# A change to a kernel

A Trainium2 kernel in raw Bass. Each change is traced through the code before it is run; then its result is given, and at the end why.

## The inputs

From the reference program:

~~~python
D_MODEL = 1024
BATCH = 1
SEQ = 1024
DEPTH = 1
PLE_DIM = 256
D_POOL = D_MODEL // 2
POOL_WINDOWS = (2, 4, 8, 16)
N_POOL_GROUPS = len(POOL_WINDOWS)
POOL_GROUP_DIM = D_POOL // N_POOL_GROUPS
SB_HEADS = 8
SB_HEAD_DIM = 64
D_SB = SB_HEADS * SB_HEAD_DIM
Q_BLOCK = 128
D_FF = ((8 * D_MODEL // 3 + 255) // 256) * 256
D_IN = D_POOL + 3 * D_SB + 2 * D_MODEL
RMS_EPS = 1e-6
ML_H = 4
ML_HD = D_MODEL // 8
ML_W = ML_H * ML_HD
ML_CONV = 4
ML_CHUNK = 64
ATT_H = 8
ATT_KV = 2
ATT_HD = 64
ATT_W = ATT_H * ATT_HD
WINDOW = 128
ATT_BLOCK = WINDOW
ROPE_THETA = 10000.0
MIX_W = ML_W + ATT_W
IN_COLS = 4 * ML_W + 2 * ML_H + ATT_W + 2 * ATT_KV * ATT_HD
D_FF_2 = 2816
FFN_CONV = 3
N_MOD = 6
_drawn_inputs = setup_inputs
def setup_inputs(seed=0):
    out = dict(first_inputs(seed))
    for name, value in second_inputs(seed + 1).items():
        if name != "x":
            out[name + "_2"] = value
    return out
def setup_inputs(seed=0):
    import zlib
    import numpy as np
    out = dict(_drawn_inputs(seed))
    spreads = {}
    factors = {'norm_mix': 4.479,
     'pool_scale': 6.354,
     'norm_ffn': 4.471,
     'norm_ple': 200.0,
     'norm_final': 2.759,
     'pre_mix_g_2': 3.991,
     'ml_conv_b_2': 64.0,
     'ml_i_b_2': 200.0,
     'ml_norm_g_2': 24.983,
     'attn_sinks_2': 51.912,
     'attn_norm_g_2': 15.416,
     'post_mix_g_2': 10.343,
     'pre_ffn_g_2': 2.919,
     'ffn_conv_b_2': 7.697,
     'post_ffn_g_2': 11.192}
    for name, (base, spread) in spreads.items():
        noise = np.random.default_rng([zlib.crc32(name.encode()), seed]).standard_normal(out[name].shape)
        drawn = base * np.exp(spread * noise) if base else spread * noise
        out[name] = __import__('jax').numpy.asarray(drawn.astype(out[name].dtype))
    for name, factor in factors.items():
        out[name] = (out[name] * factor).astype(out[name].dtype)
    return out
~~~

## The kernel

This version passes the check below. Parts that the changes do not touch are left out, as marked.

~~~python
from contextlib import ExitStack
import numpy as np
import concourse.bass as bass
from concourse import mybir
F32 = mybir.dt.float32
F32R = mybir.dt.float32r
BF16 = mybir.dt.bfloat16
ACT = mybir.ActivationFunctionType
ALU = mybir.AluOpType
AX = mybir.AxisListType
P = 128
T = 1024
D = 1024
KD = D // P
NB = T // P
HALF = 512
NH = T // HALF
# ... lines 18 to 22 left out
D_FF = 2816
KF = D_FF // P
# ... lines 25 to 27 left out
FFN_CONV = 3
# ... lines 29 to 32 left out
    at = 0
# ... lines 34 to 48 left out
def constants():
# ... lines 50 to 57 left out
    half = AT_DIM // 2
# ... lines 59 to 62 left out
    late = np.concatenate([
# ... lines 64 to 74 left out
SHARED = {name: place for place, names in {
# ... lines 76 to 97 left out
    "rotated": ("rot_sin", "q_at", "k_both"),
# ... lines 99 to 112 stand in the diff
    def __init__(self, nc, stack, known):
        self.nc, self.stack, self.known = nc, stack, known
        self.sems, self.value = {}, {}
        self.at = {}
# ... lines 117 to 122 left out
    def of(self, name, key, by=1):
        place, sem = self.sem(name)
        self.value[place] += by
        assert (name, key) not in self.at, (name, key)
        self.at[name, key] = self.value[place]
        return sem, by
# ... lines 129 to 131 left out
    def wait_ge(self, name, key):
        place, sem = self.signals.sem(name)
        known = self.signals.known
        value = known[name, key] if known else 1
        if self.past.get(place, 0) < value:
            self.past[place] = value
            self.engine.wait_ge(sem, value)
    def own(self, name):
        place, sem = self.signals.sem(name)
        value = self.signals.value[place]
        if self.past.get(place, 0) < value:
            self.past[place] = value
            self.engine.wait_ge(sem, value)
# ... lines 145 to 151 left out
        before, self.emptied[i] = self.emptied[i], emptied
# ... lines 153 to 160 left out
KH = KD // 2
# ... lines 162 to 180 stand in the diff
PRODUCTS = range(7)
PAIR_OF = {"a": "gu", "b": "gu2"}
PLAIN = 2
# ... lines 184 to 211 left out
    for _, at in FFN_PAIRS:
# ... lines 213 to 226 left out
    for at in range(PLAIN):
        units.append(("w_gate2", io["w_up_b"][at]))
        units.append(("w_up2", io["w_up_b"][KF + at]))
    for _, at in FFN_PAIRS[PLAIN:]:
# ... lines 231 to 236 left out
        for g, par, before in ((1, 0, False), (1, 0, True), (1, 1, False), (1, 1, True), (0, 0, False), (0, 1, False)):
# ... lines 238 to 240 left out
CHUNKS = mixing_chunks()
PER_PAIR = len(CHUNKS) // 4
QUADS = [CHUNKS[i][:4] for i in range(0, len(CHUNKS), 4)]
SUMS = [(j, par, g) for j, par, g, before in QUADS if g == 0 or before]
def chunk_where(fits):
    return max(i for i, (j, par, g, before, _, first, _) in enumerate(CHUNKS) if fits(j, par, g, first // 4))
def quad_where(fits):
    return max(q for q, (j, par, g, _) in enumerate(QUADS) if fits(j, par, g))
# ... lines 249 to 251 left out
def two_blocks(nc, io, known=None):
    with ExitStack() as ctx:
        S = Signals(nc, ctx, known)
# ... lines 255 to 261 left out
        def sb_in(scope, name, shape, dt=F32):
            return scope.enter_context(nc.sbuf_tensor(name, shape, dt))
# ... lines 264 to 269 left out
        mod = sb("mod", [P, 6 * KD])
        gain = sb("gain", [P, 4 * KD])
        final_gain = sb("final_gain", [P, 4, KD])
        eps_col = sb("eps_col", [P, 2])
        w_raw = sb("w_raw", [P, 2, 1024])
        w_hi = sb("w_hi", [P, 2, 1024], F32R)
# ... lines 276 to 283 stand in the diff
        h_lo = sb("h_lo", [P, KD, T], F32R)
# ... lines 285 to 291 left out
        raw = ExitStack()
# ... lines 293 to 322 left out
        x1 = sb_in(resident, "x_block1", [P, KD, T])
        ff1 = ExitStack()
        form_hi_mem = sb_in(ff1, "form_hi", [P, 3, KH, HALF], F32R)
        with ExitStack() as downs:
            x_ring_a = sb_in(downs, "x_ring_a", [P, 4, HALF])
            keep_x_a = sb_in(downs, "keep_x_a", [P, KB, HALF])
            x_hi_a = sb_in(downs, "x_hi_a", [P, 4, HALF], F32R)
            x_lo_a = sb_in(downs, "x_lo_a", [P, 4, HALF], F32R)
# ... lines 331 to 337 stand in the diff
        ple = ExitStack()
        p_hi = sb_in(ple, "p_hi", [P, 2, T], F32R)
        p_lo = sb_in(ple, "p_lo", [P, 2, T], F32R)
# ... lines 341 to 366 left out
        at = ExitStack()
# ... lines 368 to 370 left out
        with ExitStack() as turned:
            late = sb_in(turned, "late_consts", [P, 3 * P])
# ... lines 373 to 442 left out
        def vec(name, i=0, n=1):
            return vecs[:, VEC[name] + i:VEC[name] + i + n]
        def half_of(n):
            return slice(n * HALF, (n + 1) * HALF)
# ... lines 447 to 459 left out
        def h_form(mem, of, j, k):
            low = KH if j in (UP_HIGH, DIFF_4) else 0
# ... lines 462 to 466 left out
        def form_hi(j, k, of="a"):
# ... lines 468 to 472 left out
        def form_lo(j, k, of="a"):
# ... lines 474 to 478 left out
        def two_rows(q, late=0):
# ... lines 480 to 484 left out
        def w_slot(mem, slot, of="a"):
            return mem[:, (slot // 2) ^ lead[of], half_of(slot % 2)]
        def w_source(j, of="a"):
# ... lines 488 to 495 left out
        def up_banks(i):
            first = 6 - 3 * (i % 2)
            return psum[:, first:first + 2, :].rearrange("p a b -> p (a b)")
# ... lines 499 to 512 stand in the diff
            return keep[:, kt, :] if m in X_KEPT + (M_1,) else ring[:, u % 4, :]
# ... lines 514 to 524 left out
        def down_full(of, u):
            p, kt = divmod(u, KB)
            return "full", (("dn", of, p, 3) if kt == KB - 1 else ("dn", of, "unit", u))
        def down_bank(p, mi):
# ... lines 529 to 536 stand in the diff
                if p == 5:
                    return [(p, mi) for mi in range(4)] if kt == 2 else []
# ... lines 539 to 546 stand in the diff
        at_end = {
            "first": [("inv", ("a", 1, "square")), ("inv_v", ("a", 1)), ("sum", ("a", 1)), ("row_v", ("a", 5))],
            "attn": [("y", len(SUMS) - 1), ("weight_lo", LAST), ("mixed", len(QUADS) - 1)],
        }
        def tensor(e):
# ... lines 552 to 563 left out
            def project(use, n, rhs, emptied, blocks=range(KD), beside=0, row_read=None):
# ... lines 565 to 568 left out
                for at, b in enumerate(blocks):
                    high, low = w_hi[:, i, block_of(b)], w_lo[:, i, block_of(b)]
# ... lines 571 to 607 left out
            def halved(use, n, half, rhs, blocks=range(KD)):
                i, cols = n % 2, half_of(half)
                for at, b in enumerate(blocks):
                    high, low = w_hi[:, i, block_of(b)], w_lo[:, i, block_of(b)]
# ... lines 612 to 910 left out
            def gate_first(m):
                if m % 4 == 0:
                    n = take("w_pp")
                    for mi in range(4):
                        rhs_p = [(p_hi[:, k, :], p_lo[:, k, :], (("p_hi", k), ("p_lo", k))) for k in range(2)]
                        for _ in project(("pp", m + mi), n, rhs_p, (("emb", m + mi),), (2 * mi, 2 * mi + 1)):
                            pass
            rhs_ple = h_rhs("ple")
# ... lines 919 to 926 stand in the diff
# ... lines 927 to 1325 left out
        def scalar(e):
# ... lines 1327 to 1600 left out
            def part(i, name, at):
                e.copy(parts[:, at, :], gu_bank(i, {"low": UP_LOW, "two": SUM_2, "four": SUM_1}[name])).then_inc(
# ... lines 1603 to 1609 stand in the diff
# ... lines 1610 to 1617 left out
            for _, i in FFN_PAIRS:
# ... lines 1619 to 1661 left out
                else:
                    down_unit("a", 0)
# ... lines 1664 to 1680 stand in the diff
                if u == 15:
# ... lines 1682 to 1709 stand in the diff
                    unit()
                    for mi in range(4):
                        w.wait_ge("full", ("pp", m + mi))
                        if m > 0:
# ... lines 1714 to 1720 stand in the diff
                    e.activation(root_c, square_c, ACT.Ln, bias=eps_col[:, 0:1], scale=1.0).then_inc(*S.of("final_inv", "ln"))
                    w.own("inv")
                    e.activation(root_c, root_c, ACT.Exp, bias=0.0, scale=-0.5).then_inc(*S.of("final_inv", "exp"))
                    w.own("inv")
                    e.activation(half_c, root_c, ACT.Square, bias=0.0, scale=0.5 ** 0.5).then_inc(*S.of("final_inv", "square"))
# ... lines 1726 to 2238 left out
        def vector(e):
# ... lines 2240 to 2250 left out
            def add_square(stage, k, row, t):
                w.wait_ge("square", (stage, k))
                if stage != "a":
                    w.wait_ge(*added(stage, k - 1))
                elif k == 1:
                    w.wait_ge("square", (stage, 0))
                else:
                    w.own("row_v")
                e.tensor_tensor(row, row, t, ALU.add).then_inc(*S.of("row_v", (stage, k)))
# ... lines 2260 to 2480 left out
                e.tensor_tensor(mod[:, cols], pairs.whole(("mod", q))[:, 0:KH], vec("b_ada", q * KH, KH),
                                ALU.add).then_inc(*S.of("mod", q))
# ... lines 2483 to 2542 left out
            def weight_high_sum(i, of="a"):
                w.wait_ge("w_lo", (PAIR_OF[of], i, UP_HIGH))
                w.own("w_sum")
                e.tensor_tensor(w_source(DIFF_4, of), w_source(UP_HIGH, of), w_source(SUM_2, of),
                                ALU.subtract).then_inc(*S.of("w_sum", (of, i, DIFF_4)))
# ... lines 2548 to 2556 left out
            def form_two(k):
                low, late_low, late_high = x1[:, k, half_of(0)], x1[:, KH + k, half_of(0)], x1[:, KH + k, half_of(1)]
# ... lines 2559 to 2616 left out
            def gate_up(i, half):
                s = tmp[:, i % 2, half_of(half)]
                w.own("gate_scaled")
                w.wait_ge("full", ("gu", i, DIFF_4 if half else UP_HIGH))
                e.tensor_tensor(s, s, gu_bank(i, DIFF_4 if half else UP_HIGH), ALU.mult).then_inc(*S.of("up", (i, half)))
# ... lines 2622 to 2647 stand in the diff
                        made = e.tensor_tensor(raw if m == M_7 else kept, kept, raw, ALU.subtract)
                    else:
                        made = e.tensor_tensor(kept, raw, kept, ALU.subtract)
                    made.then_inc(*S.of("dn_sum", (of, "x", u)))
            def down_low(of, u):
                _, _, x_hi, x_lo = down_x(of)
                w.wait_ge("dn_xh", (of, u))
# ... lines 2655 to 2673 stand in the diff
                if i == 0:
# ... lines 2675 to 2680 stand in the diff
                    for k in range(KH):
                        form_low(DIFF_4, k, x1[:, KH + k, half_of(1)], vec("norm_ffn", KH + k))
# ... lines 2683 to 2698 left out
                if i == KF - 1:
                    w.wait_ge("w_lo", ("gu", i, SUM_1))
                    down_low("a", 1)
                w.wait_ge("silu", (i, 0))
# ... lines 2703 to 2757 stand in the diff
                    inverse("ple", norm_row, tmp[:, 0, :])
                    w.wait_ge("final_inv", "square")
                    e.scalar_tensor_tensor(out=half_c, in0=square_c, scalar=EPS, in1=half_c, op0=ALU.add,
                                           op1=ALU.mult).then_inc(*S.of("final_gain", "half"))
                    w.own("final_gain")
                    e.scalar_tensor_tensor(out=root_c, in0=half_c, scalar=1.5, in1=root_c, op0=ALU.subtract,
                                           op1=ALU.mult, reverse0=True).then_inc(*S.of("final_gain", "root"))
# ... lines 2765 to 2778 left out
                e.tensor_tensor(x1[:, m, :], x1[:, m, :], s, ALU.add).then_inc(*S.of("x1", ("ple", m)))
# ... lines 2780 to 2806 left out
                e.tensor_tensor(x1[:, m, cols], x1[:, m, cols], s, ALU.add).then_inc(*S.of("x1", ("ple", m, half)))
# ... lines 2808 to 3161 left out
                e.scalar_tensor_tensor(out=x_mid[:, m, :], in0=x_mid[:, m, :], scalar=vec("norm_final", m),
                                       in1=plain_back[:, :], op0=ALU.mult, op1=ALU.mult).then_inc(*S.of("x_final", m))
# ... lines 3164 to 3197 left out
            def tap_rest(i, n, source):
                s = tmp[:, (i + n) % 2, :]
                w.wait_ge("tap_first", (i, n))
                for q in (1, 0):
                    late = FFN_CONV - 1 - q
                    w.own("tap")
                    made = e.scalar_tensor_tensor(out=s[:, late:T], in0=source[:, 0:T - late],
                                                  scalar=vec("ffn_conv_w", 2 * KF * q + KF * n + i), in1=s[:, late:T],
                                                  op0=ALU.mult, op1=ALU.add)
                    made.then_inc(*S.of(*(("tap", ("ffn_conv", i, n)) if q else ("ffn_conv", (i, n)))))
                    yield
            def whole_rest(i, n, source):
                for _ in tap_rest(i, n, source):
                    pass
# ... lines 3212 to 3216 left out
            def back_form_low(j, q):
                w.wait_ge("form_hi", ("b", j, q))
                low = back_form(back_lo_mem, h_lo, j, q)
                source = y[:, two_rows(q), half_of(0)] if j == SUM_1 else back_form(back_raw, None, j, q)
# ... lines 3221 to 3246 left out
            def back_sum(i):
                w.wait_ge("part", ("b", i, "low"))
                w.wait_ge("full", ("gu2", i, SUM_2))
                out = gu_bank(i, SUM_2)
                e.tensor_tensor(out, out, back_parts[:, 0, :], ALU.add).then_inc(*S.of("b_sum", ("b", i)))
            def back_gate_read(i, half):
                w.wait_ge("part", ("b", i, "four" if half else "two"))
                w.wait_ge("full", ("gu2", i, DIFF_3 if half else GATE_HIGH))
                w.own("ffn_conv")
# ... lines 3256 to 3262 stand in the diff
                if m == M_2:
                    w.wait_ge("y_first", ("dn", 0, mi))
                    e.tensor_tensor(low, high, made, ALU.add).then_inc(*S.of("y_add", ("dn", p, mi)))
                elif m == M_6:
                    e.tensor_tensor(high, high, made, ALU.add).then_inc(*S.of("y_add", ("dn", p, mi)))
                    w.wait_ge("y_first", ("dn", 2, mi))
# ... lines 3269 to 3299 left out
                    back_form_low(j, q)
# ... lines 3301 to 3309 stand in the diff
                    back_gate_read(i, 1)
                    whole_rest(1, 1, pairs.whole(("up2", 1)))
# ... lines 3312 to 3319 left out
                back_gate_read(i, 0)
# ... lines 3321 to 3327 stand in the diff
                w.wait_ge("inv", ("ffn2", half, "square"))
# ... lines 3329 to 3364 left out
        def gpsimd(e):
# ... lines 3366 to 3380 left out
            def add_square(stage, k, row, t):
                w.wait_ge("square", (stage, k))
                w.wait_ge(*(("square", (stage, 0)) if k == 1 else added(stage, k - 1)))
                e.tensor_tensor(row, row, t, ALU.add).then_inc(*S.of("row_g", (stage, k)))
# ... lines 3385 to 3407 left out
            for i in range(len(CHUNKS)):
# ... lines 3409 to 3415 left out
                kept = beta[i % 4][:, 0:width]
# ... lines 3417 to 3474 left out
            for _, i in FFN_PAIRS:
# ... lines 3476 to 3478 left out
                        gate_low(KH - 1)
# ... lines 3480 to 3496 stand in the diff
                    unit()
# ... lines 3498 to 3506 left out
            def rotate(s):
                w.wait_ge("full", ("rot", s))
                w.wait_ge("in_rope", 0)
                raw = rope_in[s % 2][:, :]
# ... lines 3511 to 3653 left out
        def sync(e):
# ... lines 3655 to 3702 left out
            def raw_emptied(i, row):
# ... lines 3704 to 3708 left out
                else:
                    w.wait_ge("w_lo", ("gu", i - 1, DIFF_3))
                    w.wait_ge("w_lo", ("gu", i - 1, GATE_HIGH))
            def hidden_out(of, i):
# ... lines 3713 to 3716 left out
                    w.wait_ge("ffn_prod", i)
# ... lines 3718 to 3730 stand in the diff
                late, half = X_BLOCK[m]
                if u >= KB + 4:
                    w.wait_ge(*x_raw_read(of, u - 4))
                else:
                    w.wait_ge("full", (PAIR_OF[of], KF - 1, SUM_2))
                i = KB * late + kt
                w.wait_ge(f"hid_out{i % 2}", (of, i))
                e.dma_start(ring[:, u % 4, :], io["hidden"][i][:, half_of(half)]).then_inc(
                    *S.of(f"in_dx{u % 4}", (of, u), 16))
            def kept_loads(of, part):
                _, keep, _, _ = down_x(of)
                w.wait_ge("full", (PAIR_OF[of], KF - 1, GATE_HIGH if of == "b" and part else DIFF_3))
# ... lines 3743 to 3751 stand in the diff
                if i >= 2:
                    hidden_out("a", i - 2)
                for row in (1, 0) if i > 0 else (0, 1):
# ... lines 3755 to 3761 stand in the diff
            for part in (1, 2):
                kept_loads("a", part)
            hidden_out("a", KF - 1)
            for u in range(4, DOWN_UNITS):
# ... lines 3766 to 3773 stand in the diff
            taken[0], done[0] = ff_end, ff_end
# ... lines 3775 to 3781 stand in the diff
            def park(m):
                w.wait_ge("x1", ("ple", m) if m < 6 else ("ple", m, 1))
                e.dma_start(io["x_park"][m], x1[:, m, :]).then_inc(*S.of(f"parked{m}", "first", 16))
# ... lines 3785 to 3958 left out
            hidden_out("b", KF - 1)
            for u in range(4, DOWN_UNITS):
# ... lines 3961 to 3968 stand in the diff
            for half in range(NH):
# ... lines 3970 to 3988 left out
def layout(a):
# ... lines 3990 to 4016 left out
    for name, key in (("norm_mix", "norm_mix"), ("norm_ffn", "norm_ffn"), ("norm_ple", "norm_ple"),
                      ("norm_final", "norm_final"), ("pool_scale", "pool_scale"), ("pre_mix_g", "pre_mix_g_2"),
                      ("ml_conv_w", "ml_conv_w_2"), ("ml_conv_b", "ml_conv_b_2"), ("ml_norm_g", "ml_norm_g_2"),
                      ("attn_norm_g", "attn_norm_g_2"), ("post_mix_g", "post_mix_g_2"),
                      ("pre_ffn_g", "pre_ffn_g_2"), ("ffn_conv_w", "ffn_conv_w_2"), ("ffn_conv_b", "ffn_conv_b_2"),
                      ("post_ffn_g", "post_ffn_g_2"), ("b_ada", "b_ada_2"), ("c", "c_2")):
# ... lines 4023 to 4026 left out
# ... lines 4027 to 4033 stand in the diff
    for name, v in arrays.items():
        io[name] = nc.dram_tensor(f"in_{name}", v.shape, F32, kind="ExternalInput").ap()
    for name, shape in SCRATCH.items():
        io[name] = nc.dram_tensor(name, shape, F32, kind="Internal").ap()
# ... lines 4038 to 4048 left out
~~~

## The check

Each version is built for the chip and then run in the instruction-level simulator with its race detector on. The run must end, and the outputs must be finite and agree with the reference within bounds. A version can fail by a data race, a semaphore race, a deadlock, NaN or inf, wrong values, a read of memory that it has not written, or a refusal by the build. The simulator fills memory that was never written with NaN and refuses most reads of bytes that still belong to an earlier tile.

## Change 1, to the kernel above

~~~diff
--- before.py
+++ after.py
@@ -99,14 +99,14 @@
     "tap": ("conv_zero", "ffn_zero", "conv", "ffn_conv", "ffn_prod", "early_gated", "h_early"),
     "normed_sum": ("norm_copy", "y_normed", "x_final", "y_add"),
     "normed_sum_g": ("y_normed_g", "x_mid_g", "x_out_g"),
-    "w_sum": ("dn_sum",),
+    "w_sum": ("dn_sum", "ws_sum"),
     "form_hi": ("dn_xh",),
     "form_lo": ("dn_xl",),
     "in_x0": ("in_dw0",), "in_x1": ("in_dw1",), "in_x2": ("in_dw2",), "in_x3": ("in_dw3",),
     "in_x4": ("in_dx0",), "in_x5": ("in_dx1",), "in_x6": ("in_dx2",), "in_x7": ("in_dx3",),
-    "in_ada0": ("in_dk0",), "in_ada1": ("in_dk1",), "in_ada2": ("in_dk2",), "in_rope": ("in_dk3",),
-    "in_d0": ("in_l0",), "in_d1": ("in_l1",), "in_q0": ("in_l2",), "in_q1": ("in_l3",),
-    "in_o0": ("in_l4",), "in_o1": ("in_l5",), "in_gates": ("in_l6",), "in_decay": ("in_l7",),
+    "in_ada0": ("in_dk0",), "in_ada1": ("in_dk1",), "in_ada2": ("in_dk2",),
+    "in_d0": ("in_l0", "in_ws0"), "in_d1": ("in_l1", "in_ws1"), "in_q0": ("in_l2",), "in_q1": ("in_l3",),
+    "in_o0": ("in_l4", "ws_out0"), "in_o1": ("in_l5", "ws_out1"), "in_gates": ("in_l6",), "in_decay": ("in_l7",),
     "parked0": ("hid_out0",), "parked1": ("hid_out1",),
 }.items() for name in names}
 class Signals:
@@ -162,19 +162,23 @@
 FFN_PAIRS = [("pair", i) for i in range(KF)]
 KB = KF // 2
 M_1, M_2, M_3, M_4, M_5, M_6, M_7 = range(1, 8)
-DOWN_ORDER = {"a": (M_1, M_2, M_5, M_6, M_3, M_7, M_4), "b": (M_1, M_2, M_5, M_6, M_7, M_4, M_3)}
+DOWN_ORDER = (M_1, M_2, M_5, M_6, M_7, M_4, M_3)
 DOWN_UNITS = 7 * KB
 DOWN_WEIGHTS = {"a": "w_ffn_down", "b": "w_down_b"}
-W_BLOCK = {M_1: (0, 0), M_2: (0, 1), M_3: (0, 1), M_4: (1, 1), M_5: (1, 1), M_6: (0, 0), M_7: (1, 1)}
+W_BLOCK = {M_1: (0, 0), M_2: (0, 1), M_4: (1, 1)}
+W_SUM = {M_6: 0, M_7: 1, M_3: 2, M_5: 3}
+SUM_TILES = [(of, kt) for of in "ab" for kt in range(KF // 2)]
 X_BLOCK = {M_1: (0, 0), M_2: (1, 0), M_3: (1, 1), M_4: (1, 0), M_5: (0, 1), M_6: (1, 1), M_7: (0, 0)}
-W_KEPT, W_MADE = (M_5, M_6), (M_3, M_7)
+def sum_tiles_beside(i):
+    return [n for n in range(len(SUM_TILES)) if 1 + n * 19 // len(SUM_TILES) == i]
 X_KEPT, X_MADE = (M_5, M_6, M_4), (M_7,)
 TARGETS = {M_1: ((0, 0), (0, 1), (1, 0), (1, 1)), M_2: ((0, 0),), M_3: ((0, 1),), M_4: ((1, 0),),
            M_5: ((0, 1), (1, 1)), M_6: ((0, 1), (1, 0), (1, 1)), M_7: ((1, 0), (1, 1))}
 DOWN_BANKS = ((5, 6, 7, 0), (1, 2, 3, 4))
 KEPT_PARTS = ((0, 4), (4, 8), (8, KB))
+PLE_ROWS = (tuple(range(KD)), tuple(range(KH, KD)) + tuple(range(KH)))
 def down_at(of, u):
-    return DOWN_ORDER[of][u // KB], u % KB
+    return DOWN_ORDER[u // KB], u % KB
 def down_slot(u):
     return (u + 3) % 4
 UP_LOW, SUM_2, DIFF_3, SUM_1, UP_HIGH, GATE_HIGH, DIFF_4 = range(7)
@@ -276,8 +280,6 @@
         w_lo = sb("w_lo", [P, 2, 1024], F32R)
         tmp = sb("tmp_mem", [P, 2, T])
         norm_row = sb("norm_row", [P, T])
-        with ExitStack() as kept:
-            keep_w = sb_in(kept, "keep_w", [P, KB, HALF])
         h_hi = sb("h_hi", [P, KD, T], F32R)
         with ExitStack() as last:
             x_last = sb_in(last, "x_last", [P, KD, T])
@@ -331,7 +333,7 @@
         form_lo_mem = sb_in(ff1, "form_lo", [P, 3, KH, HALF], F32R)
         with ExitStack() as forms:
             form_raw = sb_in(forms, "form_raw", [P, 8, HALF])
-        sb_in(ff1, "before_w_sums", [P, 4, T])
+        sum_raw = [sb_in(ff1, f"sum_raw{i}", [P, 2, T]) for i in range(2)]
         w_sums = sb_in(ff1, "w_sums", [P, 2, HALF])
         parts = sb_in(ff1, "parts", [P, 2, HALF])
         ff1.close()
@@ -499,14 +501,9 @@
         def down_x(of):
             return {"a": (x_ring_a, keep_x_a, x_hi_a, x_lo_a), "b": (x_ring_b, keep_x_b, x_hi_b, x_lo_b)}[of]
         def w_form(of, u):
-            m, kt = down_at(of, u)
-            return keep_w[:, kt, :] if m in W_KEPT else w_slot(w_raw, down_slot(u), of)
-        def w_formed(of, u):
-            m, _ = down_at(of, u)
-            return ("dn_sum", (of, "w", u)) if m in W_KEPT + W_MADE else (f"in_dw{u % 4}", (of, u))
-        def w_raw_read(of, u):
-            m, _ = down_at(of, u)
-            return ("dn_sum", (of, "w", u)) if m in W_KEPT else ("w_lo", ("dn", of, u))
+            return w_slot(w_raw, down_slot(u), of)
+        def sum_part(n, j):
+            return sum_raw[n % 2][:, j // 2, half_of(j % 2)]
         def x_form(of, u):
             m, kt = down_at(of, u)
             ring, keep, _, _ = down_x(of)
@@ -529,8 +526,18 @@
             return bank(DOWN_BANKS[p % 2][mi])
         def down_added(of, p, mi, t=-1):
             if of == "a":
-                return "x1", ("dn", p, mi, TARGETS[DOWN_ORDER[of][p]][t])
+                return "x1", ("dn", p, mi, TARGETS[DOWN_ORDER[p]][t])
             return "y_first" if p in (0, 2) else "y_add", ("dn", p, mi)
+        def ple_made(k, half):
+            t = (k >= KH, half)
+            p = [p for p in range(7) if t in TARGETS[DOWN_ORDER[p]]][-1]
+            return down_added("a", p, k % KH, TARGETS[DOWN_ORDER[p]].index(t))
+        def ple_added(half, at):
+            return ("row_v" if half and at >= KH else "row_g"), ("ple", (half, PLE_ROWS[half][at]))
+        def ple_row_add(e, name, half, at):
+            cols = half_of(half)
+            return e.tensor_tensor(norm_row[:, cols], norm_row[:, cols], tmp[:, (at - 1) % 2, cols],
+                                   ALU.add).then_inc(*S.of(name, ("ple", (half, PLE_ROWS[half][at]))))
         def adds_behind(of, u):
             p, kt = u // KB - 1, u % KB
             if of == "b":
@@ -539,8 +546,9 @@
                 return [(p, kt // 2 - 2)] if p in (1, 3, 4) and kt in (4, 6, 8, 10) else []
             if p < 0 or kt < 4:
                 return []
-            todo = [(p, mi, t) for mi in range(4) for t in range(len(TARGETS[DOWN_ORDER[of][p]]))]
-            return todo[len(todo) * (kt - 4) // 7:len(todo) * (kt - 3) // 7]
+            todo = [(p, mi, t) for mi in range(4) for t in range(len(TARGETS[DOWN_ORDER[p]]))]
+            units_of = 4 if len(todo) == 4 else 7
+            return todo[len(todo) * (kt - 4) // units_of:len(todo) * (kt - 3) // units_of]
         unit_end = {}
         unit_width = [u[1].shape[-1] for u in units]
         LAST = len(CHUNKS) - 1
@@ -919,8 +927,8 @@
             for m in range(6):
                 gate_first(m)
                 if m == 0:
-                    w.wait_ge("row_v", ("ple", 7))
-                    w.wait_ge("row_g", ("ple", (7, 1)))
+                    for half in range(NH):
+                        w.wait_ge(*ple_added(half, KD - 1))
                     sum_partitions("ple", norm_row, (("inv_m", ("ple", 1)),))
                 one("w_pg", ("pg", m), rhs_ple, (("pg", m),))
             ends = [take("w_pg") for _ in range(2)]
@@ -1603,7 +1611,7 @@
                     *S.of("part", (i, name)))
             def down_unit(of, u):
                 _, _, x_hi, _ = down_x(of)
-                w.wait_ge(*w_formed(of, u))
+                w.wait_ge(f"in_dw{u % 4}", (of, u))
                 w.wait_ge(*(down_full(of, u - 4) if u >= 4 else
                             ("full", (PAIR_OF[of], KF - 1, (SUM_1, UP_HIGH, GATE_HIGH, DIFF_4)[u]))))
                 fill(("dn", of, u), down_slot(u), w_form(of, u), of)
@@ -1664,17 +1672,22 @@
                     down_unit("a", 1)
                     gate_silu(i, 0)
             taken[0], done[0] = ff_end, ff_end
-            def ple_high(k, half=None):
-                cols = slice(0, T) if half is None else half_of(half)
-                key = k if half != 1 else (k, 1)
-                e.activation(h_hi[:, k, cols], x1[:, k, cols], ACT.Copy, bias=0.0,
+            def ple_high(k, half):
+                key = (half, k) if half == (k >= KH) else k
+                e.activation(h_hi[:, k, half_of(half)], x1[:, k, half_of(half)], ACT.Copy, bias=0.0,
                              scale=vec("norm_ple", k)).then_inc(*S.of("h_hi", ("ple", key)))
-            def ple_square(k, half=None):
-                cols = slice(0, T) if half is None else half_of(half)
-                key = k if half != 1 else (k, 1)
-                out = norm_row if k == 0 else tmp[:, (k - 1) % 2, :]
+            def ple_square(k, half):
+                at = PLE_ROWS[half].index(k)
+                cols = half_of(half)
+                if at >= 3:
+                    w.wait_ge(*ple_added(half, at - 2))
+                out = norm_row if at == 0 else tmp[:, (at - 1) % 2, :]
                 e.activation(out[:, cols], x1[:, k, cols], ACT.Square, bias=0.0,
-                             scale=1.0).then_inc(*S.of("square", ("ple", key)))
+                             scale=1.0).then_inc(*S.of("square", ("ple", (half, k))))
+            def ple_row(k, half):
+                w.wait_ge(*ple_made(k, half))
+                ple_high(k, half)
+                ple_square(k, half)
             for u in range(2, DOWN_UNITS):
                 p, kt = divmod(u, KB)
                 down_unit("a", u)
@@ -1682,28 +1695,18 @@
                     for k in range(2):
                         w.wait_ge(f"in_p{k}", 0)
                         e.copy(p_hi[:, k, :], p_raw[:, k, :]).then_inc(*S.of("p_hi", k))
-                if p == 6 and kt in (0, 2, 4, 6):
-                    k = kt // 2
-                    w.wait_ge(*down_added("a", 4, k))
-                    w.wait_ge("dn_sum", ("a", "w", 6 * KB - 1))
-                    ple_high(k)
-                    if 0 < k < 3:
-                        w.wait_ge(f"hid_out{k - 1}", ("a", KF - 3 + k))
-                    elif k == 3:
-                        w.wait_ge("row_g", ("ple", k - 2))
-                    ple_square(k)
-            for k in range(KH, KD):
-                w.wait_ge(*down_added("a", 5, k - KH))
-                ple_high(k, 1)
-                w.wait_ge("row_g", ("ple", k - 2) if k < KH + 2 else ("ple", (k - 2, 1)))
-                ple_square(k, 1)
+                if p == 3 and kt in (0, 2, 4, 6):
+                    if kt == 0:
+                        for n in (KF - 2, KF - 1):
+                            w.wait_ge(f"hid_out{n % 2}", ("a", n))
+                    ple_row(kt // 2, 0)
+                elif p == 6 and kt < 4:
+                    ple_row(KH + kt, 1)
+                elif p == 6 and 6 <= kt < 10:
+                    ple_row(KH + kt - 6, 0)
+            for k in range(KH):
+                ple_row(k, 1)
             ahead(1)
-            for k in range(KH, KD):
-                w.wait_ge(*down_added("a", 6, k - KH))
-                ple_high(k, 0)
-                if k >= KH + 2:
-                    w.wait_ge("row_v", ("ple", k - 2))
-                ple_square(k, 0)
             w.wait_ge("gain", "all")
             for m in range(6):
                 if m % 4 == 0:
@@ -1714,7 +1717,7 @@
                             w.wait_ge("pg_emb", m + mi - 4)
                         e.copy(emb[mi][:, :], pairs.whole(("pp", m + mi))).then_inc(*S.of("emb", m + mi))
                 if m == 0:
-                    w.wait_ge("row_v", ("ple", 7))
+                    w.wait_ge(*ple_added(1, KD - 1))
                     inverse("ple", norm_row, tmp[:, 0, :])
                     square_c, root_c, half_c, gain_c = (final_gain[:, i, :] for i in range(4))
                     w.wait_ge("final_gain", "square")
@@ -2622,26 +2625,11 @@
             def down_sums(of, u):
                 ring, keep, _, _ = down_x(of)
                 m, kt = down_at(of, u)
-                raw, kept = w_slot(w_raw, down_slot(u), of), keep_w[:, kt, :]
-                if m in W_KEPT + W_MADE:
-                    w.wait_ge(f"in_dw{u % 4}", (of, u))
-                    if m == M_5:
-                        w.wait_ge("in_dk3", (of, KB - 1))
-                    else:
-                        w.wait_ge("dn_sum", (of, "w", DOWN_ORDER[of].index(M_5 if m == M_6 else M_6) * KB + kt))
-                    if m == M_6:
-                        w.wait_ge("w_lo", ("dn", of, DOWN_ORDER[of].index(M_5) * KB + kt))
-                    if m == M_5:
-                        e.tensor_tensor(kept, kept, raw, ALU.add).then_inc(*S.of("dn_sum", (of, "w", u)))
-                    elif m == M_6:
-                        e.tensor_tensor(kept, kept, raw, ALU.subtract).then_inc(*S.of("dn_sum", (of, "w", u)))
-                    else:
-                        e.tensor_tensor(raw, raw, kept, ALU.subtract).then_inc(*S.of("dn_sum", (of, "w", u)))
                 raw, kept = ring[:, u % 4, :], keep[:, kt, :]
                 if m in X_KEPT + X_MADE:
                     w.wait_ge(f"in_dx{u % 4}", (of, u))
                     if m != M_5:
-                        w.wait_ge("dn_sum", (of, "x", DOWN_ORDER[of].index(M_5 if m == M_6 else M_6) * KB + kt))
+                        w.wait_ge("dn_sum", (of, "x", DOWN_ORDER.index(M_5 if m == M_6 else M_6) * KB + kt))
                     else:
                         w.wait_ge(*x_formed(of, kt))
                     if m == M_7 or m == M_4:
@@ -2655,19 +2643,33 @@
                 e.tensor_tensor(x_lo[:, u % 4, :], x_form(of, u), x_hi[:, u % 4, :].bitcast(F32),
                                 ALU.subtract).then_inc(*S.of("dn_xl", (of, u)))
             def down_add(p, mi, t):
-                m = DOWN_ORDER["a"][p]
+                m = DOWN_ORDER[p]
                 row, half = TARGETS[m][t]
                 out = x1[:, KH * row + mi, half_of(half)]
                 w.wait_ge("full", ("dn", "a", p, mi))
-                before = [q for q in range(p) if TARGETS[m][t] in TARGETS[DOWN_ORDER["a"][q]]]
+                before = [q for q in range(p) if TARGETS[m][t] in TARGETS[DOWN_ORDER[q]]]
                 if before:
                     q = before[-1]
-                    w.wait_ge(*down_added("a", q, mi, TARGETS[DOWN_ORDER["a"][q]].index(TARGETS[m][t])))
+                    w.wait_ge(*down_added("a", q, mi, TARGETS[DOWN_ORDER[q]].index(TARGETS[m][t])))
                 else:
                     w.wait_ge("form_hi", (DIFF_4, KH - 1))
                 e.tensor_tensor(out, out, down_bank(p, mi), ALU.subtract if m == M_4 else ALU.add).then_inc(
                     *S.of("x1", ("dn", p, mi, TARGETS[m][t])))
+            def first_tile_sums(n):
+                low, high, late, high_late = (sum_part(n, j) for j in range(4))
+                w.wait_ge(f"in_ws{n % 2}", (n, 1))
+                e.tensor_tensor(high_late, high, high_late, ALU.add).then_inc(*S.of("ws_sum", (n, M_5)))
+                w.own("ws_sum")
+                e.tensor_tensor(high, low, high, ALU.subtract).then_inc(*S.of("ws_sum", (n, M_7)))
+            def last_tile_sums(n):
+                low, high, late, high_late = (sum_part(n, j) for j in range(4))
+                w.own("ws_sum")
+                e.tensor_tensor(low, high_late, low, ALU.subtract).then_inc(*S.of("ws_sum", (n, M_6)))
+                w.own("ws_sum")
+                e.tensor_tensor(late, late, low, ALU.subtract).then_inc(*S.of("ws_sum", (n, M_3)))
             for _, i in FFN_PAIRS:
+                for n in sum_tiles_beside(i):
+                    first_tile_sums(n)
                 if i >= 2:
                     w.wait_ge(f"hid_out{i % 2}", ("a", i - 2))
                 b_sum(i)
@@ -2675,6 +2677,8 @@
                     for k in range(2, KH):
                         form_low(SUM_1, k, form_raw[:, KH + k, :])
                 weight_high_sum(i)
+                for n in sum_tiles_beside(i):
+                    last_tile_sums(n)
                 if i == 0:
                     add_square("ffn", KD - 1, norm_row[:, :], tmp[:, (KD - 2) % 2, :])
                 if i == 0:
@@ -2703,55 +2707,57 @@
                 gate_norm(i, 0, "gate_scaled")
                 gate_up(i, 0)
                 gate_up(i, 1)
+            def gains():
+                w.own("mod")
+                e.scalar_tensor_tensor(out=gain[:, 0:KD], in0=mod[:, KD:2 * KD], scalar=1.0, in1=vec("pre_mix_g", 0, KD),
+                                       op0=ALU.add, op1=ALU.mult).then_inc(*S.of("gain", 0))
+                w.own("gain")
+                e.tensor_tensor(gain[:, 0:KD], gain[:, 0:KD], vec("norm_final", 0, KD), ALU.mult).then_inc(*S.of("gain", 1))
+                e.tensor_tensor(gain[:, KD:2 * KD], mod[:, 2 * KD:3 * KD], vec("post_mix_g", 0, KD),
+                                ALU.mult).then_inc(*S.of("gain", 2))
+                e.scalar_tensor_tensor(out=gain[:, 2 * KD:3 * KD], in0=mod[:, 4 * KD:5 * KD], scalar=1.0,
+                                       in1=vec("pre_ffn_g", 0, KD), op0=ALU.add, op1=ALU.mult).then_inc(*S.of("gain", 3))
+                e.tensor_tensor(gain[:, 3 * KD:4 * KD], mod[:, 5 * KD:6 * KD], vec("post_ffn_g", 0, KD),
+                                ALU.mult).then_inc(*S.of("gain", "all"))
+                e.tensor_tensor(final_gain[:, 0, :], vec("norm_final", 0, KD), vec("norm_final", 0, KD),
+                                ALU.mult).then_inc(*S.of("final_gain", "square"))
+            def ple_low(k, half):
+                key, cols = (half, k) if half == (k >= KH) else k, half_of(half)
+                w.wait_ge("h_hi", ("ple", key))
+                e.scalar_tensor_tensor(out=h_lo[:, k, cols], in0=x1[:, k, cols], scalar=vec("norm_ple", k),
+                                       in1=h_hi[:, k, cols].bitcast(F32), op0=ALU.mult,
+                                       op1=ALU.subtract).then_inc(*S.of("h_lo", ("ple", key)))
             for u in range(2, DOWN_UNITS):
+                p, kt = divmod(u, KB)
                 if u + 2 < DOWN_UNITS:
                     down_sums("a", u + 2)
                 down_low("a", u)
-                for p, mi, t in adds_behind("a", u):
-                    down_add(p, mi, t)
-                if u == 18:
+                for add in adds_behind("a", u):
+                    down_add(*add)
+                if u == 15:
+                    gains()
+                elif u == 18:
                     for k in range(2):
                         w.wait_ge("p_hi", k)
                         e.tensor_tensor(p_lo[:, k, :], p_raw[:, k, :], p_hi[:, k, :].bitcast(F32),
                                         ALU.subtract).then_inc(*S.of("p_lo", k))
-            w.own("mod")
-            e.scalar_tensor_tensor(out=gain[:, 0:KD], in0=mod[:, KD:2 * KD], scalar=1.0, in1=vec("pre_mix_g", 0, KD),
-                                   op0=ALU.add, op1=ALU.mult).then_inc(*S.of("gain", 0))
-            w.own("gain")
-            e.tensor_tensor(gain[:, 0:KD], gain[:, 0:KD], vec("norm_final", 0, KD), ALU.mult).then_inc(*S.of("gain", 1))
-            e.tensor_tensor(gain[:, KD:2 * KD], mod[:, 2 * KD:3 * KD], vec("post_mix_g", 0, KD),
-                            ALU.mult).then_inc(*S.of("gain", 2))
-            e.scalar_tensor_tensor(out=gain[:, 2 * KD:3 * KD], in0=mod[:, 4 * KD:5 * KD], scalar=1.0,
-                                   in1=vec("pre_ffn_g", 0, KD), op0=ALU.add, op1=ALU.mult).then_inc(*S.of("gain", 3))
-            e.tensor_tensor(gain[:, 3 * KD:4 * KD], mod[:, 5 * KD:6 * KD], vec("post_ffn_g", 0, KD),
-                            ALU.mult).then_inc(*S.of("gain", "all"))
-            square_c, root_c, half_c, gain_c = (final_gain[:, i, :] for i in range(4))
-            e.tensor_tensor(square_c, vec("norm_final", 0, KD), vec("norm_final", 0, KD),
-                            ALU.mult).then_inc(*S.of("final_gain", "square"))
-            def ple_low(k, half=None):
-                cols = slice(0, T) if half is None else half_of(half)
-                key = k if half != 1 else (k, 1)
-                w.wait_ge("h_hi", ("ple", key))
-                e.scalar_tensor_tensor(out=h_lo[:, k, cols], in0=x1[:, k, cols], scalar=vec("norm_ple", k),
-                                       in1=h_hi[:, k, cols].bitcast(F32), op0=ALU.mult,
-                                       op1=ALU.subtract).then_inc(*S.of("h_lo", ("ple", key)))
-            for k in range(KH):
-                ple_low(k)
-            for k in range(KH, KD):
-                ple_low(k, 1)
+                elif p == 3 and kt in (1, 3, 5, 7):
+                    ple_low(kt // 2, 0)
+                elif p == 6 and 1 <= kt < 5:
+                    ple_low(KH + kt - 1, 1)
+                elif p == 6 and 7 <= kt:
+                    ple_low(KH + kt - 7, 0)
             for mi in range(4):
                 down_add(6, mi, 0)
                 if mi > 0:
-                    ple_low(KH + mi - 1, 0)
-            for k in range(KH, KD):
-                w.wait_ge("square", ("ple", k))
-                w.wait_ge(*(("row_g", ("ple", KH - 1)) if k == KH else ("row_v", ("ple", k - 1))))
-                e.tensor_tensor(norm_row[:, half_of(0)], norm_row[:, half_of(0)], tmp[:, (k - 1) % 2, half_of(0)],
-                                ALU.add).then_inc(*S.of("row_v", ("ple", k)))
-                if k == KH:
-                    ple_low(KD - 1, 0)
+                    ple_low(mi - 1, 1)
+            ple_low(KH - 1, 1)
+            for at in range(KH, KD):
+                w.wait_ge("square", ("ple", (1, PLE_ROWS[1][at])))
+                w.wait_ge(*ple_added(1, at - 1))
+                ple_row_add(e, "row_v", 1, at)
+            square_c, root_c, half_c, gain_c = (final_gain[:, i, :] for i in range(4))
             w.own("gain")
-            w.wait_ge("h_hi", ("ple", KD - 1))
             w.wait_ge(*down_full("a", DOWN_UNITS - 1))
             for m in range(6):
                 if m == 0:
@@ -3256,7 +3262,7 @@
                 e.tensor_tensor(gate_in[:, half_of(1 - half)], back_parts[:, 1 - half, :], gu_bank(i, DIFF_3),
                                 ALU.add).then_inc(*S.of("gate", ("b", i, half)))
             def back_add(p, mi):
-                m = DOWN_ORDER["b"][p]
+                m = DOWN_ORDER[p]
                 low, low_late, high, high_late = (y[:, KH * row + mi, half_of(half)] for row in range(2) for half in range(2))
                 made = down_bank(p, mi)
                 w.wait_ge("full", ("dn", "b", p, mi))
@@ -3301,9 +3307,9 @@
             whole_rest(1, 0, pairs.whole(("gate2", 1)))
             for q in range(2):
                 back_form_low(SUM_1, q)
+            back_sum(PLAIN)
+            weight_high_sum(PLAIN, "b")
             for _, i in FFN_PAIRS[PLAIN:]:
-                back_sum(i)
-                weight_high_sum(i, "b")
                 if i == PLAIN:
                     for q in range(2):
                         back_form_low(GATE_HIGH, q)
@@ -3321,7 +3327,14 @@
                 whole_rest(i, 0, gate_in)
                 if i == KF - 1:
                     down_low("b", 2)
-                whole_rest(i, 1, up_banks(i))
+                late_taps = tap_rest(i, 1, up_banks(i))
+                next(late_taps)
+                if i < KF - 1:
+                    back_sum(i + 1)
+                for _ in late_taps:
+                    pass
+                if i < KF - 1:
+                    weight_high_sum(i + 1, "b")
                 ffn_product(i)
             def end_inverse(half):
                 t, r = tmp[:, 1, half_of(half)], norm_row[:, half_of(half)]
@@ -3480,17 +3493,24 @@
                 if i < KF - 1:
                     for j in (UP_LOW, SUM_2, DIFF_3, SUM_1):
                         fill_pair(i + 1, j)
+            def ple_added_row(half, at):
+                w.wait_ge("square", ("ple", (half, PLE_ROWS[half][at])))
+                if at == 1:
+                    w.wait_ge("square", ("ple", (half, PLE_ROWS[half][0])))
+                else:
+                    w.wait_ge(*ple_added(half, at - 1))
+                ple_row_add(e, "row_g", half, at)
             for u in range(DOWN_UNITS):
                 fill(("dn", "a", u), down_slot(u), w_form("a", u), "a")
                 p, kt = divmod(u, KB)
-                if p == 6 and kt in (3, 5, 7):
-                    add_square("ple", kt // 2, norm_row[:, :], tmp[:, (kt // 2 - 1) % 2, :])
+                if p == 3 and kt in (4, 6, 8):
+                    ple_added_row(0, kt // 2 - 1)
+                elif p == 6 and 3 <= kt < 6:
+                    ple_added_row(1, kt - 2)
+                elif p == 6 and 8 <= kt:
+                    ple_added_row(0, kt - 4)
             taken[0], done[0] = ff_end, ff_end
-            for k in range(KH, KD):
-                w.wait_ge("square", ("ple", (k, 1)))
-                w.own("row_g")
-                e.tensor_tensor(norm_row[:, half_of(1)], norm_row[:, half_of(1)], tmp[:, (k - 1) % 2, half_of(1)],
-                                ALU.add).then_inc(*S.of("row_g", ("ple", (k, 1))))
+            ple_added_row(0, KD - 1)
             ahead(1)
             for m in range(KD):
                 if m % 4 == 0:
@@ -3718,13 +3738,33 @@
                 e.dma_start(io["hidden"][i], tmp[:, i % 2, :]).then_inc(*S.of(f"hid_out{i % 2}", (of, i), 16))
             def w_load(of, u):
                 m, kt = down_at(of, u)
-                row, late = W_BLOCK[m]
                 if u >= 4:
-                    w.wait_ge(*w_raw_read(of, u - 4))
+                    w.wait_ge("w_lo", ("dn", of, u - 4))
                 else:
                     w.wait_ge("w_lo", (PAIR_OF[of], KF - 1, (GATE_HIGH, UP_LOW, DIFF_4, DIFF_3)[u]))
-                e.dma_start(w_slot(w_raw, down_slot(u), of),
-                            io[DOWN_WEIGHTS[of]][KB * late + kt][:, half_of(row)]).then_inc(*S.of(f"in_dw{u % 4}", (of, u), 16))
+                if m in W_SUM:
+                    n = SUM_TILES.index((of, kt))
+                    w.wait_ge(f"ws_out{n % 2}", n)
+                    source = io["down_sums"][n][:, HALF * W_SUM[m]:HALF * (W_SUM[m] + 1)]
+                else:
+                    row, late = W_BLOCK[m]
+                    source = io[DOWN_WEIGHTS[of]][KB * late + kt][:, half_of(row)]
+                e.dma_start(w_slot(w_raw, down_slot(u), of), source).then_inc(*S.of(f"in_dw{u % 4}", (of, u), 16))
+            def sum_load(n):
+                of, kt = SUM_TILES[n]
+                if n >= 2:
+                    w.wait_ge(f"ws_out{n % 2}", n - 2)
+                else:
+                    w.wait_ge("form_lo", (SUM_1, KH - 1))
+                    w.wait_ge("form_lo_g", (GATE_HIGH, KH - 1))
+                for late in range(2):
+                    e.dma_start(sum_raw[n % 2][:, late, :], io[DOWN_WEIGHTS[of]][KB * late + kt]).then_inc(
+                        *S.of(f"in_ws{n % 2}", (n, late), 16))
+            def sum_out(n):
+                for m in W_SUM:
+                    w.wait_ge("ws_sum", (n, m))
+                e.dma_start(io["down_sums"][n], sum_raw[n % 2][:, :, :].rearrange("p a b -> p (a b)")).then_inc(
+                    *S.of(f"ws_out{n % 2}", n, 16))
             def x_load(of, u):
                 m, kt = down_at(of, u)
                 ring, _, _, _ = down_x(of)
@@ -3743,9 +3783,6 @@
                 for kt in range(*KEPT_PARTS[part]):
                     w.wait_ge(f"hid_out{kt % 2}", (of, kt))
                     e.dma_start(keep[:, kt, :], io["hidden"][kt][:, half_of(0)]).then_inc(*S.of(f"in_dk{part}", (of, kt), 16))
-            def kept_w_load(of, kt):
-                w.wait_ge("full", (PAIR_OF[of], KF - 1, DIFF_4))
-                e.dma_start(keep_w[:, kt, :], io[DOWN_WEIGHTS[of]][kt][:, half_of(1)]).then_inc(*S.of("in_dk3", (of, kt), 16))
             for m in range(KD - 3):
                 unit()
             for i in range(KF):
@@ -3755,7 +3792,13 @@
                     raw_emptied(i, row)
                     c = ff_first + 2 * i + row
                     e.dma_start(w_raw[:, c % 2, 0:unit_width[c]], units[c][1]).then_inc(*S.of(f"in_w{c % 2}", c, 16))
+                for n in sum_tiles_beside(i - 1):
+                    sum_out(n)
+                for n in sum_tiles_beside(i):
+                    sum_load(n)
             hidden_out("a", KF - 2)
+            for n in (20, 21):
+                w.wait_ge(f"ws_out{n % 2}", n)
             kept_loads("a", 0)
             for u in range(4):
                 w_load("a", u)
@@ -3766,8 +3809,6 @@
                 w_load("a", u)
                 if u >= KB:
                     x_load("a", u)
-                if u < KB + 4:
-                    kept_w_load("a", u - 4)
                 if u == KB:
                     for k in range(2):
                         e.dma_start(p_raw[:, k, :], io["p"][k]).then_inc(*S.of(f"in_p{k}", 0, 16))
@@ -3775,7 +3816,7 @@
             c = ff_end
             for n in range(2):
                 for u in (DOWN_UNITS - 4 + 2 * n, DOWN_UNITS - 3 + 2 * n):
-                    w.wait_ge(*w_raw_read("a", u))
+                    w.wait_ge("w_lo", ("dn", "a", u))
                 e.dma_start(w_raw[:, (c + n) % 2, 0:unit_width[c + n]], units[c + n][1]).then_inc(
                     *S.of(f"in_w{(c + n) % 2}", c + n, 16))
             done[0] = ff_end + 2
@@ -3961,8 +4002,6 @@
                 w_load("b", u)
                 if u >= KB:
                     x_load("b", u)
-                if u < KB + 4:
-                    kept_w_load("b", u - 4)
                 if u == 3 * KB:
                     for k in range(KD):
                         e.dma_start(x_last[:, k, :], io["x_park"][k]).then_inc(*S.of(f"in_l{k}", "last", 16))
@@ -4027,7 +4066,7 @@
     out["vecs"] = vecs
     out["consts"], out["masks"], out["late_consts"], out["rope"] = constants()
     return out
-SCRATCH = {"hidden": (KF, P, T), "x_park": (KD, P, T), "row_park": (P, T), "o_park": (4, P, T), "gate_i": (4, T), "gate_f": (4, T),
+SCRATCH = {"hidden": (KF, P, T), "down_sums": (KF, P, 2 * T), "x_park": (KD, P, T), "row_park": (P, T), "o_park": (4, P, T), "gate_i": (4, T), "gate_f": (4, T),
            "chunk_end": (2, 32), "chunk_m": (2, 4, 8), "m_rows": (32, P), "w_rows": (32, P), "decay_row": (32,)}
 def build(nc, arrays, known=None):
     io = {}
~~~

### Trace

1. Hunks in order.
   - SHARED: `ws_sum` joins `w_sum`; `in_rope` loses `in_dk3`; `in_ws0/1` join `in_d0/1`; `ws_out0/1` join `in_o0/1`.
   - Constants: one DOWN_ORDER for both blocks, plus W_SUM, SUM_TILES, PLE_ROWS and `sum_tiles_beside`.
   - Memory: `keep_w` goes; `sum_raw` replaces the 16 KiB `before_w_sums`.
   - Helpers: `w_form`, `sum_part`, `ple_made`, `ple_added`, `ple_row_add`, and a new rate in `adds_behind`.
   - Tensor: waits on the last row adds of both halves.
   - Scalar: `ple_high`/`ple_square` work per half, inside the down loop at p 3 and 6 and after it.
   - Vector: weight sums beside the pairs, `gains` at u = 15, `ple_low` inside the loop, a new tail; block b moves `back_sum` and `weight_high_sum`.
   - Gpsimd: `ple_added_row`.
   - Sync: `sum_load`, `sum_out`, and `w_load` from `down_sums`.
   - SCRATCH: `down_sums` (22, 128, 2048).

2. Is every tile made once, in time? `1 + n*19//22`: n = 0 and 1 give i = 1, n = 2 gives 2, n = 7 and 8 give 7, n = 14 and 15 give 13, n = 21 gives 19. Sync at i issues the raw loads, then `sum_out` for i-1's tiles, then `sum_load` for i's. Tile 8 (slot 0) waits for `ws_out0` of tile 6, issued just before. Tile 21 goes out at sync's i = 20, and `for n in (20, 21)` waits for it. All 22 are covered.

3. Do the sums have the right values? `sum_part` j = 0..3 is low, high, late, high_late. M_5 = high + high_late into j 3; M_7 = low - high into j 1; M_6 = M_5 - low into j 0; M_3 = late - M_6 into j 2. The removed code made kept = high + high_late, then minus low, late minus kept, and high_late minus kept = low - high. W_SUM {M_6: 0, M_7: 1, M_3: 2, M_5: 3} matches the flattened layout. The Trainium skill's VectorE page says a same-engine read after write needs a semaphore; `w.own("ws_sum")` stands before each dependent sum.

4. Can `sum_raw` be overwritten early? It lies on `form_raw` (8 × 2 KiB = 16 KiB). The first loads wait for `form_lo (SUM_1, KH - 1)` and `form_lo_g (GATE_HIGH, KH - 1)`. Later loads wait for the out-DMA of n-2, which waited for all four sums. `keep_x_a` rows 8 to 10 and `x_hi_a` also lie there, and `kept_loads("a", 0)` follows the wait on tiles 20 and 21. The slot's two loads share a semaphore, but the reader waits for key (n, 1), the total of both. This closes as far as the printed lines show; the body of `form_low` is left out.

5. Is `x1` final when `ple_high` reads it? Target (0,0) is in M_1 and M_2, last p = 1. Target (1,1) is last in M_7, p = 4. Target (1,0) is last in M_4, p = 5. Target (0,1) is last in M_3, p = 6. For p = 1 there are four adds, so `units_of` is 4 and they fall at p 2, kt 4 to 7; scalar reads from p 3 kt 0. For p = 5 they fall at p 6, kt 4 to 7; scalar reads at kt 6 to 9, each two units behind. No cycle forms here: at kt 9 row 7 needs the add made at vector's kt 7.

6. Row adds and `tmp` slots, half 0. Gpsimd does at 1, 2, 3 at p 3 kt 4, 6, 8. Scalar's square at = 3 (p 3 kt 6) waits for add at = 1, issued at gpsimd's kt 4. Gpsimd does at 4, 5, 6 at p 6 kt 8, 9, 10, and 7 after its loop. Scalar's square at = 7 (kt 9) waits for add 5, which is at gpsimd's kt 9 behind `fill` of that same unit. Scalar's `down_unit` for kt 9 has already been issued before `ple_row`, so its high part is available to that fill. No cycle.

7. Half 1, first four rows. PLE_ROWS[1] = (4, 5, 6, 7, 0, 1, 2, 3). Scalar squares at 0 to 3 at p 6 kt 0 to 3; at = 3 waits for add at = 1, which gpsimd makes at kt 3 after the fill of unit kt 3. Scalar issued `down_unit` for kt 3 first. Adds 2 and 3 follow at kt 4 and 5. This holds too.

8. Half 1, the tail on scalar: `for k in range(KH): ple_row(k, 1)`. Each does `ple_high`, then `ple_square`.
   - k = 0: at = 4, waits for `ple_added(1, 2)`, a `row_g`, done.
   - k = 1: at = 5, waits for `ple_added(1, 3)`, a `row_g`, done.
   - k = 2: `ple_high(2, 1)` increments `h_hi ("ple", 2)`; at = 6, so it waits for `ple_added(1, 4)`. Half is 1 and 4 >= KH, so this is `row_v ("ple", (1, 0))`, a vector add.
   - k = 3: `ple_high(3, 1)` increments `h_hi ("ple", 3)`, issued only after k = 2's square.

9. The same stretch on vector: down_add(6, 0), down_add(6, 1), ple_low(0, 1), down_add(6, 2), ple_low(1, 1), down_add(6, 3), ple_low(2, 1), then `ple_low(KH - 1, 1)`, and only then `for at in range(KH, KD)` with the `row_v` adds. `ple_low(3, 1)` has half 1 and k >= KH false, so its key is 3 and it executes `w.wait_ge("h_hi", ("ple", 3))`.

10. Do these close a cycle? Vector stands at `ple_low(3, 1)` until scalar's `ple_high(3, 1)`. Scalar stands before that, in `ple_square(2, 1)`, until vector's `row_v` add at = 4, which lies behind `ple_low(3, 1)` in vector's program. Could another increment satisfy either wait? `self.at[name, key]` is the cumulative count at exactly that increment, and the `row_v` add for at 4 comes later in vector's stream than anything issued so far; likewise `h_hi` key 3 is scalar's last one of this stage. Could `past` drop a wait? It holds only counts the engine has already awaited, and neither is reached earlier. The removed code broke this very ring: it made the `row_v` add for k = KH first and only then `if k == KH: ple_low(KD - 1, 0)`. The new tail has no such interleaving.

11. Is there a fault met sooner? `gains` at u = 15 reads `mod` after `w.own("mod")`. `norm_row` and `tmp` are written at p 3 only after both `hid_out` waits. `h_hi` writes follow products issued after the pairs' matmuls, so the old operand is no longer read. `w_load` for M in W_SUM reads DRAM after the awaited out-DMAs. In block b, `next(late_taps)` and `back_sum(i + 1)` lie after the block-a tail, so they are not reached. No earlier failure appears in the printed lines.

12. Weighing: the ring between scalar's third tail square and vector's last `ple_low` depends only on program order in two queues, so it occurs on every schedule. The weight sums, slots and DRAM scratch hold. The forecast is that the run stops with scalar and vector waiting on each other at the end of the first block's down projection.

Verdict before the run: it deadlocks (chance of passing: 3 in 100).

### Result

The version deadlocked.

~~~text
DeadlockException: Deadlock detected!
simulate(): machine quiescent with 33 timeline(s) still parked — deadlock:
  core 0 I-16217: parked on SemWait { wait: SyncWait { sync_type: semaphore, id: 107, ant_name: Some("s_row_v"), wait_mode: sem_ge_imm, wait_value: Some(9), wait_reg: None }, receive_overhead_ns: 8 }
  core 0 I-21003: parked on SemWait { wait: SyncWait { sync_type: semaphore, id: 100, ant_name: Some("s_h_hi"), wait_mode: sem_ge_imm, wait_value: Some(32), wait_reg: None }, receive_overhead_ns: 7 }
  core 0 I-24314: parked on SemWait { wait: SyncWait { sync_type: semaphore, id: 101, ant_name: Some("s_w_hi"), wait_mode: sem_ge_imm, wait_value: Some(292), wait_reg: None }, receive_overhead_ns: 8 }
  core 0 I-26239: parked on SemWait { wait: SyncWait { sync_type: semaphore, id: 101, ant_name: Some("s_w_hi"), wait_mode: sem_ge_imm, wait_value: Some(292), wait_reg: None }, receive_overhead_ns: 0 }
  core 0 I-7366: parked on SemWait { wait: SyncWait { sync_type: semaphore, id: 101, ant_name: Some("s_w_hi"), wait_mode: sem_ge_imm, wait_value: Some(292), wait_reg: None }, receive_overhead_ns: 29 }
[cut]
~~~

## Trying a fix

Step 10 found this ring. `s_row_v` at 9 fits scalar's `ple_square(2, 1)` waiting for vector's add at 4; `s_h_hi` at 32 fits vector's `ple_low(KH - 1, 1)`. The printed `s_w_hi` 292 waits are likely downstream; the message is cut after them.

~~~diff
--- before.py
+++ after.py
@@ -2752,9 +2752,10 @@
                 if mi > 0:
                     ple_low(mi - 1, 1)
-            ple_low(KH - 1, 1)
             for at in range(KH, KD):
                 w.wait_ge("square", ("ple", (1, PLE_ROWS[1][at])))
                 w.wait_ge(*ple_added(1, at - 1))
                 ple_row_add(e, "row_v", 1, at)
+                if at == KH:
+                    ple_low(KH - 1, 1)
             square_c, root_c, half_c, gain_c = (final_gain[:, i, :] for i in range(4))
             w.own("gain")
~~~

Add 4 needs only square 4 and gpsimd's add 3, both reachable. It frees square 6, then `ple_high(3, 1)` and `ple_low(3, 1)`. Add 5 follows and frees square 7. No count or space changes. The remaining risk is a second fault hidden by the ring, chiefly block b's earlier `back_sum(i + 1)` or the shared `ws_out` semaphores, whose neighbours are partly left out. Chance of passing: 85 in 100.

The patched version passed the check.

The run bears out the ring and shows no second fault behind it; it tests the order in the simulator, and the patched version was not run on a chip. The patch cures the fault and silences nothing: all weight sums, helpers and waits of the change stay. Add 5, which needs only square 5 and add 4, still stands behind `ple_low(KH - 1, 1)`.

## Why change 1 failed

Each engine runs its own stream in order, so two waits that each need a later increment of the other can never end; the code's two tails show such a pair. Before the change, vector made the `row_v` add for `KH` ahead of `ple_low(KD - 1, 0)`, and that order protected the tail. The hang page of the Trainium skill lists an unsatisfiable set of semaphore waits as a cause, so a chip would hang too (not run).

The trace in hindsight. Steps 8 to 10 decided it, and they hold. Step 4 rested partly on the left-out `form_low` body; the patched version keeps those sum tiles and `sum_raw` and passed the simulator, which settles nothing for the chip.

To carry over. When one engine frees a slot that another engine refills, and the order of either stream changes, list both streams in program order and check that the instruction freeing the slot does not stand behind a wait for something the refilling engine issues after its own wait for that slot.
